# A change to a kernel

A Trainium2 kernel in raw Bass. Each change is traced through the code before it is run; then its result is given, and at the end why.

## The inputs

From the reference program:

~~~python
D_MODEL = 1024
BATCH = 1
SEQ = 1024
DEPTH = 1
POOL_WIDTH = D_MODEL // 2
POOL_WINDOWS = (2, 4, 8, 16)
POOL_GROUP = POOL_WIDTH // len(POOL_WINDOWS)
LRU_WIDTH = D_MODEL - POOL_WIDTH
LRU_HEADS = 8
LRU_HEAD_DIM = LRU_WIDTH // LRU_HEADS
CONV_WIDTH = 4
LRU_C = 8.0
MIX_WIDTH = POOL_WIDTH + LRU_WIDTH
IN_WIDTH = POOL_WIDTH + 2 * LRU_WIDTH
D_FF = ((8 * D_MODEL // 3 + 255) // 256) * 256
EPS = 1e-6
kernel_name = "hymba_pool_rglru_block"
_drawn_inputs = setup_inputs
def setup_inputs(seed: int = 0) -> dict:
    key = jax.random.key(seed)
    ks = jax.random.split(key, 24)
    f32 = jnp.float32
    def nrm(k, shape, fan_in):
        return jax.random.normal(k, shape, f32) * (fan_in ** -0.5)
    def gain(k, shape):
        return 1.0 + 0.05 * jax.random.normal(k, shape, f32)
    x = jax.random.normal(ks[0], (BATCH, SEQ, D_MODEL), f32)
    ln1_g = gain(ks[1], (DEPTH, D_MODEL))
    w_in = nrm(ks[2], (DEPTH, D_MODEL, IN_WIDTH), D_MODEL)
    pool_w = nrm(ks[3], (DEPTH, len(POOL_WINDOWS), POOL_GROUP, POOL_GROUP), POOL_GROUP)
    pool_scale = 1.0 + 0.1 * jax.random.normal(ks[4], (DEPTH, POOL_WIDTH), f32)
    conv_w = nrm(ks[5], (DEPTH, CONV_WIDTH, LRU_WIDTH), CONV_WIDTH)
    conv_b = 0.02 * jax.random.normal(ks[6], (DEPTH, LRU_WIDTH), f32)
    w_a = nrm(ks[7], (DEPTH, LRU_HEADS, LRU_HEAD_DIM, LRU_HEAD_DIM), LRU_HEAD_DIM)
    b_a = 0.02 * jax.random.normal(ks[8], (DEPTH, LRU_WIDTH), f32)
    w_i = nrm(ks[9], (DEPTH, LRU_HEADS, LRU_HEAD_DIM, LRU_HEAD_DIM), LRU_HEAD_DIM)
    b_i = 0.02 * jax.random.normal(ks[10], (DEPTH, LRU_WIDTH), f32)
    u = jax.random.uniform(ks[11], (DEPTH, LRU_WIDTH), f32, minval=0.9, maxval=0.999)
    s = u ** (1.0 / LRU_C)
    lam = jnp.log(s) - jnp.log1p(-s)
    gn_pool_g = gain(ks[12], (DEPTH, POOL_WIDTH))
    gn_lru_g = gain(ks[13], (DEPTH, LRU_WIDTH))
    w_out = nrm(ks[14], (DEPTH, MIX_WIDTH, D_MODEL), MIX_WIDTH)
    ln2_g = gain(ks[15], (DEPTH, D_MODEL))
    w_ffn_gate = nrm(ks[16], (DEPTH, D_MODEL, D_FF), D_MODEL)
    w_ffn_up = nrm(ks[17], (DEPTH, D_MODEL, D_FF), D_MODEL)
    w_ffn_down = nrm(ks[18], (DEPTH, D_FF, D_MODEL), D_FF)
    lnf_g = gain(ks[19], (D_MODEL,))
    return {"x": x, "ln1_g": ln1_g, "w_in": w_in, "pool_w": pool_w, "pool_scale": pool_scale,
            "conv_w": conv_w, "conv_b": conv_b, "w_a": w_a, "b_a": b_a, "w_i": w_i, "b_i": b_i,
            "lam": lam, "gn_pool_g": gn_pool_g, "gn_lru_g": gn_lru_g, "w_out": w_out,
            "ln2_g": ln2_g, "w_ffn_gate": w_ffn_gate, "w_ffn_up": w_ffn_up,
            "w_ffn_down": w_ffn_down, "lnf_g": lnf_g}
def setup_inputs(seed=0):
    import zlib
    import numpy as np
    out = dict(_drawn_inputs(seed))
    spreads = {}
    factors = {'b_a': 21.86, 'b_i': 8.0}
    for name, (base, spread) in spreads.items():
        noise = np.random.default_rng([zlib.crc32(name.encode()), seed]).standard_normal(out[name].shape)
        drawn = base * np.exp(spread * noise) if base else spread * noise
        out[name] = __import__('jax').numpy.asarray(drawn.astype(out[name].dtype))
    for name, factor in factors.items():
        out[name] = (out[name] * factor).astype(out[name].dtype)
    return out
~~~

## The kernel

This version passes the check below. Parts that the changes do not touch are left out, as marked.

~~~python
from contextlib import ExitStack
import concourse.bass as bass
from concourse import mybir
# ... lines 4 to 9 stand in the diff
def hymba_pool_rglru_block(nc, x, ln1_g, w_in, pool_w, pool_scale, conv_w, conv_b, w_a, b_a, w_i, b_i,
                           lam, gn_pool_g, gn_lru_g, w_out, ln2_g, w_gate, w_up, w_down, lnf_g, out):
    S, D = x.shape[1], x.shape[2]
    HALF = S // 2
    TT = S // P
    KT = D // P
    GW = pool_w.shape[1] * pool_w.shape[2]
    GT = GW // P
    TAPS = conv_w.shape[1]
    HD = w_a.shape[2]
    F = w_gate.shape[2]
    FT = F // P
    NP = FT // 2
    KH = KT // 2
    PAD = 16
    WINDOWS = (2, 4, 8, 16)
    EPS = 1e-6
    LRU_C = 8.0
    COLS = list(range(GT, 2 * GT)) + list(range(GT)) + list(range(2 * GT, 3 * GT))
    NC_IN = len(COLS)
    POOL0, GATE0 = GT, 2 * GT
    xf = x.rearrange("b s d -> (b s) d")
    outf = out.rearrange("b s d -> (b s) d")
    w_in_v = w_in[0].rearrange("(k p) n -> p k n", p=P)
    w_out_v = w_out[0].rearrange("(k p) n -> p k n", p=P)
    w_gate_v = w_gate[0].rearrange("(k p) n -> p k n", p=P)
    w_up_v = w_up[0].rearrange("(k p) n -> p k n", p=P)
    hid_ops = nc.dram_tensor("hid_ops", [NP, 7, P, HALF], F32, kind="Internal")
    with ExitStack() as ctx:
        BASE = (nc.sbuf_base + 255) // 256 * 256
        ctx.enter_context(nc.sbuf_tensor("arena", [P, 207 * 256], F32))
        def at(name, kib, shape, dt=F32):
            return nc.alloc_sbuf_tensor_at(name, shape, dt, offset=BASE + int(kib * KIB))
# ... lines 43 to 116 left out
        d_lo = [at(f"d_lo{s}", RING_H[4][s], [P, 512], F32R) for s in range(STEPS)]
        DN_AT = FREE_B21 + FREE_T3 + FREE_T1 + FREE_T4 + FREE_B22 + FREE_END[5:]
        DN_ORDER = [("11", k) for k in range(NP)] + [(b, k) for k in range(NP) for b in ("22", "12")] \
            + [("21", k) for k in range(NP)]
        dn = {bk: at(f"dn{bk[0]}_{bk[1]}", DN_AT[j], [P, 512]) for j, bk in enumerate(DN_ORDER)}
        fin_sq = at("fin_sq", 192.25, [P, D])
        g_row = at("g_row", 198.5, [P, D])
        rb = at("rb", 198.5, [P, HALF])
        diag = at("diag", 152.25, [P, HALF])
        ones_sq = at("ones_sq", 206.5, [P, P])
        ident = at("ident", 202.5, [P, P])
        vec = at("vec", 203, [P, 64])
        invp = at("invp", 203.25, [P, PAD])
        ones = at("ones", 203.375, [P, 8])
        ssq = at("ssq", 203.5, [P, 3 * TT])
        ssq_a = at("ssq_a", 203.625, [P, TT])
        var = at("var", 203.75, [P, 3 * TT])
        var_a = at("var_a", 203.875, [P, TT])
        sd = at("sd", 204, [P, 3 * TT])
        rstd = at("rstd", 204.25, [P, 3 * TT])
        tmp = at("tmp", 204.5, [P, 3 * TT])
        gvar = at("gvar", 204.75, [P, 2 * TT])
        gsd = at("gsd", 205, [P, 2 * TT])
        grstd = at("grstd", 205.25, [P, 2 * TT])
        sp = at("sp", 205.5, [P, 8, GT])
        g_rows = at("g_rows", 136.25, [KT, P])
        g_col = at("g_col", 140.25, [P, KT])
# ... lines 144 to 149 stand in the diff
            return ctx.enter_context(nc.semaphore(name))
        x_in = [sem(f"x_in{t}") for t in range(TT)]
        rows_in, grow_in, small_in = sem("rows_in"), sem("grow_in"), sem("small_in")
        g_rows_in = sem("g_rows_in")
        w_in_slot = [sem(f"w_in_slot{s}") for s in range(2)]
        w0_right_in, w2_in = sem("w0_right_in"), sem("w2_in")
        wo_in = sem("wo_in")
        gu_in = [sem(f"gu_in{s}") for s in range(2)]
        gate_1_in = sem("gate_1_in")
        hid_out = sem("hid_out")
        h_raw_in = [sem(f"h_raw_in{s}") for s in range(STEPS)]
        dn_in = {bk: sem(f"dn_in{bk[0]}_{bk[1]}") for bk in DN_ORDER if bk[0] != "12"}
        for k in range(NP):
            dn_in["12", k] = dn_in["22", k]
        stored = sem("stored")
        consts = sem("consts")
        zeroed = sem("zeroed")
        w_lo_ok = sem("w_lo_ok")
        ix_ok = sem("ix_ok")
        ssum_ok = sem("ssum_ok")
        nlo_a_ok = sem("nlo_a_ok")
        r_lo_ok = sem("r_lo_ok")
        sq_ok = sem("sq_ok")
        sd_ok = sem("sd_ok")
        n_hi_ok = sem("n_hi_ok")
        w_hi_ok = sem("w_hi_ok")
        exp_ok = sem("exp_ok")
# ... lines 177 to 200 left out
        var_ok = sem("var_ok")
# ... lines 202 to 204 left out
        clamp_ok = sem("clamp_ok")
        scan_ok = sem("scan_ok")
        d_ok = sem("d_ok")
        pool_y = sem("pool_y")
        lmul_ok = sem("lmul_ok")
        lru_y = sem("lru_y")
        ys_lo_ok, wo_lo_ok = sem("ys_lo_ok"), sem("wo_lo_ok")
        op_evac = sem("op_evac")
        nlo_b_ok = sem("nlo_b_ok")
        t_ok = sem("t_ok")
        t_lo_ok = sem("t_lo_ok")
        wsum_ok = sem("wsum_ok")
        u2_ok, u3_ok, c22_ok, c21_ok, c12_ok = (sem(n) for n in ("u2_ok", "u3_ok", "c22_ok", "c21_ok", "c12_ok"))
        hid1_ok, hid2_ok = sem("hid1_ok"), sem("hid2_ok")
        hsum_ok = sem("hsum_ok")
        h_lo_ok, d_lo_ok = sem("h_lo_ok"), sem("d_lo_ok")
        keep_ok = sem("keep_ok")
        var_a_ok, var_half_ok = sem("var_a_ok"), sem("var_half_ok")
        fin_g_ok = sem("fin_g_ok")
        dsum_ok = sem("dsum_ok")
        d_evac = sem("d_evac")
        fin_rstd_ok = sem("fin_rstd_ok")
        fin_ok = sem("fin_ok")
        vT_ok = sem("vT_ok")
        gT_ok = sem("gT_ok")
        bcast_ok = sem("bcast_ok")
        xT_ok = sem("xT_ok")
# ... lines 232 to 237 stand in the diff
        ent_ok = sem("ent_ok")
        step_ok = sem("step_ok")
        tail_ok = sem("tail_ok")
        VEC, row = {}, 0
        for name, rows in (("conv_w", TAPS * GT), ("conv_b", GT), ("b_a", GT), ("b_i", GT), ("lam", GT),
                           ("pool_scale", GT), ("gn_pool", GT), ("gn_lru", GT)):
            VEC[name] = row
            row += rows
        NROWS = row
        def v(name, j):
            return vec[:, VEC[name] + j:VEC[name] + j + 1]
        def f32(ap):
            return ap.bitcast(F32)
        def cols(c):
            return slice(c * P, (c + 1) * P)
        def half(i):
            return slice(i * HALF, (i + 1) * HALF)
        def padded(i):
            return slice(PAD + i * HALF, PAD + (i + 1) * HALF)
        ssum = [rg, ag]
        ssq_next = ig
        wo_raw = w_raw[:].rearrange("p s k n -> p (s k n)").rearrange("p (k n) -> p k n", k=GT)
        OUT = [(q, m) for q in range(2) for m in range(TT)] + [(q, m) for m in range(TT) for q in (2, 3)]
        WO_ORDER = (0, 1, 3, 2)
        def y_parts(g, m):
            if g == 0:
                return y0_hi[m][:], y0_lo[m][:]
            return y1_hi[:, :, cols(m)], y1_lo[:, :, cols(m)]
# ... lines 266 to 272 left out
        OPENS = ("M1", "M6", "M5")
# ... lines 274 to 340 left out
        UNITS = [(0, 0), (1, 0), (2, 0), (0, 1), (1, 1), (2, 1)] + [(c, i) for c in range(3, NC_IN) for i in range(2)]
# ... lines 342 to 351 left out
        U_BY_ACT = [(c, i) for c in range(NC_IN) for i in range(2) if i == 1 or not POOL0 <= c < GATE0]
# ... lines 353 to 359 left out
        def _(sp_q):
            def load_w_in(c):
# ... lines 362 to 364 left out
                sp_q.dma_start(w_tiles(c)[0], w_in_v[:, :, cols(COLS[c])])\
                    .then_inc(w2_in if c == 2 else w_in_slot[c % 2], 16)
            def load_first(b, done_):
                k = slice(KH * b, KH * (b + 1))
                sp_q.dma_start(w_raw[:, 0, k], w_in_v[:, k, cols(COLS[0])]).then_inc(done_, 16)
            def load_x(t):
                sp_q.dma_start(h[:, t, :], xf[cols(t), :]).then_inc(x_in[t], 16)
# ... lines 372 to 399 left out
            for c in range(3, NC_IN):
                load_w_in(c)
            for j, q in enumerate(WO_ORDER):
                if j == 0:
                    sp_q.wait_ge(w_hi_ok, w_count(NC_IN - 1))
                    sp_q.wait_ge(w_lo_ok, w_count(NC_IN - 1))
# ... lines 406 to 410 left out
            sp_q.wait_ge(u_first_ok, NC_IN)
            sp_q.dma_start(g_row[:], ln2_g.to_broadcast([P, D])).then_inc(grow_in, 16)
            def load_gu(f):
                for w, view in enumerate((w_gate_v, w_up_v)):
                    sp_q.dma_start(gu_raw[f % 2][:, w], view[:, :, cols(f)]).then_inc(gu_in[f % 2], 16)
# ... lines 416 to 419 left out
            sp_q.dma_start(gu_raw[1][:, 0], w_gate_v[:, :, cols(1)]).then_inc(gate_1_in, 16)
            sp_q.wait_ge(op_ok, 4 * TT)
            sp_q.dma_start(gu_raw[1][:, 1], w_up_v[:, :, cols(1)]).then_inc(gu_in[1], 16)
# ... lines 423 to 466 left out
            for j, t in enumerate(FIN_ORDER):
                if j < 4:
                    sp_q.wait_ge(fin_act_ok, j + 1)
                    sp_q.dma_start(outf[cols(t), :], h[:, t, :]).then_inc(stored, 16)
                else:
                    sp_q.wait_ge(fin_act_ok, j + 1)
                    sp_q.dma_start(outf[cols(t), 0:512], h[:, t, 0:512]).then_inc(stored, 16)
                    sp_q.wait_ge(fin_ok, j - 3)
                    sp_q.dma_start(outf[cols(t), 512:1024], h[:, t, 512:1024]).then_inc(stored, 16)
            sp_q.wait_ge(stored, 16 * (TT + 4))
        @block.gpsimd
        def _(pool):
            steps = 0
            def step(ins):
                nonlocal steps
                steps += 1
                ins.then_inc(zeroed, 1)
                pool.wait_ge(zeroed, steps)
            step(pool.memset(ident[:], 0.0))
            pool.affine_select(out=ident[:], in_=ident[:], compare_op=ALU.not_equal, fill=1.0, base=0,
                               pattern=[[-1, P]], channel_multiplier=1).then_inc(consts, 1)
            pool.memset(ones[:], 1.0).then_inc(consts, 1)
# ... lines 489 to 493 left out
            step(pool.memset(gate_w[0][:], 0.0))
            step(pool.memset(gate_w[1][:], 0.0))
            for c in range(NC_IN):
                p = c - POOL0 - 2
                if 1 <= p < GT:
                    pool.wait_ge(psq_ok, 2 * p + 2)
                    if p >= 2:
                        pool.wait_ge(ssum_ok, p - 1)
                    pool.tensor_tensor(ssum[0][:], ssum[0][:], ssq_next[:], ALU.add).then_inc(ssum_ok, 1)
            def add_lru_squares(g):
                pool.wait_ge(lsq_ok, g + 1)
                if g >= 2:
                    pool.wait_ge(ssum_ok, GT - 1 + g - 1)
                pool.tensor_tensor(ssum[1][:], ssum[1][:], ssq_next[:], ALU.add).then_inc(ssum_ok, 1)
            add_lru_squares(1)
            def nT_lo_a(m):
                pool.wait_ge(raw_ok, 2 * m + 1)
                pool.wait_ge(n_hi_ok, 2 * (TT + m) + 1)
                pool.tensor_tensor(nT_lo[:, 0:KH, cols(m)], raw[0][:, :, cols(m)], f32(nT_hi[:, 0:KH, cols(m)]),
# ... lines 513 to 518 left out
            for n in range(2 * TT):
# ... lines 520 to 522 left out
                pool.tensor_tensor(lo, y[g][:, :, cols(m)], f32(hi), ALU.subtract).then_inc(ys_lo_ok, 1)
# ... lines 524 to 536 left out
        def _(act):
# ... lines 538 to 555 left out
            def nT_hi_part(n):
                for b in range(2):
                    act.wait_ge(xT_ok, 2 * n + b + 1)
                    bank = pt_of(n)[b]
                    if n >= TT:
                        act.copy(raw[b][:, :, cols(n % TT)], bank[:].rearrange("p (k n) -> p k n", k=4))\
                            .then_inc(raw_ok, 1)
                    act.copy(nT_hi[:, 4 * b:4 * b + 4, cols(n % TT)],
# ... lines 564 to 569 left out
            def norm_sqrt(n, lo, hi):
                act.wait_ge(var_ok, n)
# ... lines 572 to 577 left out
            act.activation(early[:], ones[:], ACT.Sqrt)
            act.wait_ge(gT_ok, 1)
            act.copy(g_col[:], psum[2][:, 0:KT]).then_inc(g_col_ok, 1)
            act.wait_ge(g_col_ok, 1)
            split_first(1)
            for k in X_ORDER[0][0:4]:
                x_hi(0, k)
            split_first(0)
            for k in X_ORDER[0][4:8]:
                x_hi(0, k)
            split_w(1)
            act.wait_ge(consts, NCONST)
            x_squares(4)
            x_squares(5)
            norm_sqrt(1, *BATCHES[0])
            split_w(2)
            x_squares(6)
            x_squares(7)
            norm_sqrt(2, *BATCHES[1])
            for t in range(4):
                x_squares(t)
            norm_sqrt(3, *BATCHES[2])
            act.wait_ge(vT_ok, 1)
            act.copy(vec[:, 0:NROWS], psum[3][:, 0:NROWS]).then_inc(vec_ok, 1)
            for k in range(KT):
                x_hi(1, k)
            act.wait_ge(bcast_ok, 1)
            act.copy(rb[:], pg[0][:]).then_inc(rb_ok, 1)
            act.wait_ge(abs_ok, 1)
# ... lines 607 to 614 stand in the diff
                        act.wait_ge(xc_ok, c - 1)
                    elif c < GATE0 + 2:
                        act.wait_ge(d_ok, c - 1 - POOL0)
                    else:
                        act.wait_ge(lmul_ok, c - 1 - GATE0)
                if i == 0:
                    act.wait_ge(u_first_ok, c + 1)
                if c < POOL0:
                    if i == 0 and c == 0:
                        act.wait_ge(vec_ok, 1)
                    if i == 0 and c >= 2:
                        act.wait_ge(gates_ok, 4 * (c - 1))
                        act.wait_ge(ix_ok, c - 1)
                    if i == 0:
                        src_ = ub[c % 2][:, padded(0)]
                    else:
                        src_ = pj[u % 4][:]
                        act.copy(ub[c % 2][:, padded(i)], src_)
                    act.activation(xc[c % 2][:, half(i)], src_, ACT.Identity,
                                   bias=v("conv_b", c), scale=v("conv_w", (TAPS - 1) * GT + c)).then_inc(u_ok, 1)
                elif c < GATE0:
                    act.copy(ub[c % 2][:, padded(i)], pj[u % 4][:]).then_inc(u_ok, 1)
                else:
                    src_ = ub[c % 2][:, padded(0)] if i == 0 else pj[u % 4][:]
                    act.activation(ub[c % 2][:, padded(i)], src_, ACT.Gelu_apprx_tanh).then_inc(u_ok, 1)
            def sigmoids(j, i):
                for g, (dst, bias) in enumerate(((rg[:], "b_a"), (ig_ring[j % 2], "b_i"))):
# ... lines 642 to 659 left out
            def pool_squares(p):
                for i in range(2):
                    w = 2 * p + i
                    act.wait_ge(poolmm_ok, w + 1)
                    if w == 0:
                        act.wait_ge(a_ok, GT)
                    if w == 2:
                        act.wait_ge(scan_ok, GT)
                    if p >= 2 and i == 0:
                        act.wait_ge(ssum_ok, p - 1)
                    dst = ssum[0] if p == 0 else ssq_next
                    act.activation(dst[:, half(i)], pg[w % 2][:], ACT.Square, scale=v("pool_scale", p))\
                        .then_inc(psq_ok, 1)
            def pool_weights_hi():
                act.wait_ge(small_in, 16 * 5)
                act.wait_ge(rb_ok, 1)
                act.copy(pw_hi[:], pool_ws[:]).then_inc(pw_hi_ok, 1)
            def pool_hi(p):
                act.wait_ge(d_ok, p + 1)
                if p == 3:
                    act.wait_ge(scan_ok, GT)
                act.copy(pd_hi[p][:], xc[p % 2][:]).then_inc(pd_hi_ok, 1)
            def lru_squares(g):
                act.wait_ge(lmul_ok, g + 1)
                if g >= 1:
                    act.wait_ge(ssum_ok, GT - 1 + g - 1)
                dst = ssum[1] if g == 0 else ssq_next
                act.activation(dst[:], y[1][:, g, :], ACT.Square).then_inc(lsq_ok, 1)
            def split_wo(q):
                act.wait_ge(wo_in, 16 * (WO_ORDER.index(q) + 1))
# ... lines 690 to 696 stand in the diff
                    act.wait_ge(lmul_ok, GT)
                act.copy(wo_hi[q][:], wo_raw).then_inc(wo_hi_ok, 1)
            def group_sqrt(g):
                act.wait_ge(var_ok, NB + g + 1)
                act.activation(gsd[:, g * TT:(g + 1) * TT], gvar[:, g * TT:(g + 1) * TT], ACT.Sqrt).then_inc(sd_ok, 1)
            def y_hi_part(n):
                if n == 0:
                    act.wait_ge(proj_ok, 2 * (NC_IN - 1))
                    act.wait_ge(pool_y, 2 * GT)
                if n == 2:
                    act.wait_ge(proj_ok, 2 * NC_IN)
                g, m = n // TT, n % TT
                if n == TT:
                    act.wait_ge(lru_y, GT)
                if g == 1:
                    act.wait_ge(ys_lo_ok, m + 1)
                act.copy(y_parts(g, m)[0], y[g][:, :, cols(m)]).then_inc(ys_hi_ok, 1)
            evacuate(0, 0)
            evacuate(0, 1)
            evacuate(1, 0)
            evacuate(1, 1)
            split_w(3)
            sigmoids(0, 0)
            for c in range(2, NC_IN):
                if c == POOL0 + 1:
                    sigmoids(GT - 1, 0)
                    split_w(c + 2)
                    evacuate(c, 1)
                    sigmoids(GT - 1, 1)
                    pool_hi(0)
                    decay(GT - 1)
                    root(GT - 1)
                    continue
                if 1 <= c - 2 < GT:
                    sigmoids(c - 2, 0)
                if 0 <= c - 2 < GT:
# ... lines 733 to 745 stand in the diff
                    group_sqrt(0)
                evacuate(c, 1)
                if c == POOL0:
                    pool_weights_hi()
                if GT <= c - 2 < NC_IN - 4:
                    split_w(c + 2)
                if c - 1 >= GATE0:
                    lru_squares(c - 1 - GATE0)
                if c == NC_IN - 2:
                    split_wo(0)
            def hi_entry(n):
                f, name = ENTRIES[n]
                if name in WSUMS:
                    act.wait_ge(wsum_ok, wsum_count(f, name))
                else:
                    if f == 1:
                        act.wait_ge(gate_1_in, 16)
                    if n > 5:
                        act.wait_ge(gu_in[f % 2], gu_count(f))
                    elif f == 0:
                        act.wait_ge(gu_in[0], gu_count(0))
                if n < 4:
                    act.wait_ge(op_ok, 2 * TT)
                elif n < 7:
                    act.wait_ge(op_ok, 4 * TT)
                elif n == 7:
                    act.wait_ge(ent_ok, done(4))
# ... lines 773 to 934 left out
            for s in range(EARLY, NSTEP):
# ... lines 936 to 939 left out
                if s == 6 * NP:
                    act.activation(early[:], ones[:], ACT.Sqrt)
# ... lines 942 to 967 left out
        def _(dve):
            steps = finished = 0
            def step(ins):
                nonlocal steps
                steps += 1
                ins.then_inc(dve_step, 1)
                dve.wait_ge(dve_step, steps)
            def rsqrt(var_, sd_, out_, tmp_, ready=None):
                step(dve.reciprocal(out_, sd_))
                if out_.shape[1] == 1:
                    step(dve.scalar_tensor_tensor(out=tmp_, in0=out_, scalar=var_, in1=out_, op0=ALU.mult, op1=ALU.mult))
                else:
                    step(dve.tensor_tensor(tmp_, out_, out_, ALU.mult))
                    step(dve.tensor_tensor(tmp_, tmp_, var_, ALU.mult))
                step(dve.tensor_scalar(tmp_, tmp_, -0.5, 1.5, ALU.mult, ALU.add))
                if ready is None:
                    step(dve.tensor_tensor(out_, out_, tmp_, ALU.mult))
# ... lines 985 to 989 left out
            def variance(lo, hi):
                dve.wait_ge(sq_ok, sq_pos(hi - 1) + 1)
                dve.tensor_scalar(var[:, lo:hi], ssq[:, lo:hi], 1.0 / D, EPS, ALU.mult, ALU.add).then_inc(var_ok, 1)
# ... lines 993 to 995 left out
            def normalise(n):
                if n >= TT + 2:
                    dve.wait_ge(xT_ok, 2 * (n - 1))
                if n == TT:
                    dve.wait_ge(grow_in, 16)
                    dve.wait_ge(proj_ok, 2 * NC_IN)
# ... lines 1002 to 1046 left out
            for t in range(4):
                dve.tensor_scalar(diag[:, cols(t)], ident[:], rstd[:, t:t + 1], None, ALU.mult).then_inc(diag_ok, 1)
# ... lines 1049 to 1056 left out
            def softplus():
# ... lines 1058 to 1061 left out
                step(dve.tensor_scalar(s1, e, 2.0, None, ALU.add))
                step(dve.reciprocal(s1, s1))
                step(dve.tensor_tensor(s1, s1, e, ALU.mult))
                step(dve.tensor_tensor(s2, s1, s1, ALU.mult))
                step(dve.tensor_scalar(acc, s2, 1.0 / 19, None, ALU.mult))
                for k in range(17, 1, -2):
                    step(dve.scalar_tensor_tensor(out=acc, in0=acc, scalar=1.0 / k, in1=s2, op0=ALU.add, op1=ALU.mult))
                step(dve.scalar_tensor_tensor(out=acc, in0=acc, scalar=1.0, in1=s1, op0=ALU.add, op1=ALU.mult))
                step(dve.tensor_scalar(pos, L, -1.0, 0.0, ALU.mult, ALU.max))
                step(dve.scalar_tensor_tensor(out=acc, in0=acc, scalar=2.0, in1=pos, op0=ALU.mult, op1=ALU.add))
                dve.tensor_scalar(sp[:, 6], acc, LRU_C / 2, None, ALU.mult).then_inc(decay_ok, 1)
                dve.tensor_scalar(sp[:, 7], acc, -LRU_C, None, ALU.mult).then_inc(decay_ok, 1)
            def convolve(j):
                dve.wait_ge(u_first_ok, j + 1)
                dve.wait_ge(u_ok, u_count(j))
                for k in range(TAPS - 1):
                    off = PAD - (TAPS - 1) + k
                    ins = dve.scalar_tensor_tensor(out=xc[j % 2][:], in0=ub[j % 2][:, off:off + S],
                                                   scalar=v("conv_w", k * GT + j), in1=xc[j % 2][:],
                                                   op0=ALU.mult, op1=ALU.add)
                    if k < TAPS - 2:
                        step(ins)
                ins.then_inc(xc_ok, 1)
# ... lines 1085 to 1090 left out
            def scan(j):
                dve.wait_ge(sqrt_ok, j + 1)
                dve.wait_ge(a_ok, j + 1)
                step(dve.scalar_tensor_tensor(out=t2, in0=ag[:], scalar=1.0, in1=t2, op0=ALU.add, op1=ALU.mult))
                dve.wait_ge(ix_ok, j + 1)
                b = ig_ring[j % 2]
                step(dve.tensor_tensor(b, b, t2, ALU.mult))
                dve.tensor_tensor_scan(y[1][:, j, :], ag[:], b, 0.0, ALU.mult, ALU.add).then_inc(scan_ok, 1)
# ... lines 1099 to 1104 left out
            def window_mean(p):
                w, src = WINDOWS[p], ub[p % 2]
                dve.wait_ge(u_first_ok, POOL0 + p + 1)
                dve.wait_ge(u_ok, u_count(POOL0 + p))
# ... lines 1109 to 1111 left out
                for k in range(p + 1):
                    lag = 1 << k
                    step(dve.tensor_tensor(nxt[:, PAD:], cur[:, PAD:], cur[:, PAD - lag:PAD - lag + S], ALU.add))
                    cur, nxt, other = nxt, other, nxt
                if p >= 2:
                    dve.wait_ge(poolmm_ok, 2 * (p - 1))
                d = xc[p % 2]
                step(dve.scalar_tensor_tensor(out=d[:], in0=cur[:, PAD:], scalar=1.0 / w, in1=src[:, PAD:],
                                              op0=ALU.mult, op1=ALU.subtract))
                step(dve.scalar_tensor_tensor(out=dfix[:], in0=invp[:], scalar=1.0 / w, in1=cur[:, PAD:2 * PAD],
                                              op0=ALU.max, op1=ALU.mult))
                dve.tensor_tensor(d[:, 0:PAD], dfix[:], src[:, PAD:2 * PAD], ALU.subtract).then_inc(d_ok, 1)
            def pool_output(p):
                for i in range(2):
                    w = 2 * p + i
                    dve.wait_ge(psq_ok, w + 1)
                    dve.tensor_scalar(y[0][:, p, half(i)], pg[w % 2][:], v("pool_scale", p), v("gn_pool", p),
                                      ALU.mult, ALU.mult).then_inc(pool_y, 1)
            def gate_lru(g):
                c = GATE0 + g
                dve.wait_ge(u_ok, u_count(c))
                dve.tensor_tensor(y[1][:, g, :], y[1][:, g, :], ub[c % 2][:, PAD:], ALU.mult).then_inc(lmul_ok, 1)
            def lru_gain(g):
                dve.wait_ge(lsq_ok, g + 1)
                dve.tensor_scalar(y[1][:, g, :], y[1][:, g, :], v("gn_lru", g), None, ALU.mult).then_inc(lru_y, 1)
            def split_wo(q):
                dve.wait_ge(wo_hi_ok, WO_ORDER.index(q) + 1)
                if q == 3:
                    dve.wait_ge(proj_ok, 2 * NC_IN)
                    dve.tensor_tensor(wo_lo3[0][:], wo_raw[:, 0:2], f32(wo_hi[3][:, 0:2]), ALU.subtract)
                    dve.tensor_tensor(wo_lo3[1][:], wo_raw[:, 2:4], f32(wo_hi[3][:, 2:4]), ALU.subtract)\
# ... lines 1143 to 1152 stand in the diff
                rsqrt(gvar[:, t], gsd[:, t], grstd[:, t], tmp[:, 0:TT])
            for c in range(NC_IN):
                if c == POOL0 + 1:
                    first_half(c)
                    pool_weights_lo()
                    gate_input(GT - 1)
                    pool_lo(0)
                    clamp(GT - 1)
                    window_mean(1)
                    split_w(c + 2)
                    first_half(c + 1)
                    pool_lo(1)
                    pool_output(0)
                    scan(GT - 1)
                    split_w(c + 3)
                    continue
                if c >= 2 and c != POOL0 + 2:
                    first_half(c)
                if 0 <= c - 2 < GT:
                    clamp(c - 2)
                    gate_input(c - 2)
                    split_w(c + 2)
                    scan(c - 2)
                if c > POOL0 + 2:
                    if c - POOL0 - 2 < GT:
                        pool_output(c - POOL0 - 2)
                    if c - POOL0 - 1 < GT:
                        pool_lo(c - POOL0 - 1)
                if c < POOL0:
                    convolve(c)
                    if c == 0:
                        softplus()
                    if c == 1:
                        split_w(3)
                elif c < GATE0:
                    window_mean(c - POOL0)
                else:
                    if c == NC_IN - 1:
                        group_variance(0)
                        group_rsqrt(0)
                    gate_lru(c - GATE0)
                    if c > GATE0:
                        lru_gain(c - GATE0 - 1)
                if GT < c - 2 < NC_IN - 4:
                    split_w(c + 2)
                if c == NC_IN - 2:
                    split_wo(0)
            def add_projection(n):
                q, m = OUT[n]
                g, ch = q // 2, q % 2
                dst = h[:, m, ch * 512:(ch + 1) * 512]
                dve.wait_ge(op_ok, n + 1)
                dve.scalar_tensor_tensor(out=dst, in0=pj[n % 4][:], scalar=grstd[:, g * TT + m:g * TT + m + 1],
                                         in1=dst, op0=ALU.mult, op1=ALU.add).then_inc(op_evac, 1)
            for n in range(2 * TT):
# ... lines 1208 to 1213 stand in the diff
                if n == 7:
                    group_rsqrt(1)
                if n == TT:
                    split_wo(3)
                if n == TT + 3:
                    split_wo(2)
            def nT_lo_b(m):
                dve.wait_ge(raw_ok, 2 * m + 2)
                dve.wait_ge(n_hi_ok, 2 * (TT + m) + 2)
                dve.tensor_tensor(nT_lo[:, KH:KT, cols(m)], raw[1][:, :, cols(m)], f32(nT_hi[:, KH:KT, cols(m)]),
                                  ALU.subtract).then_inc(nlo_b_ok, 1)
            def t_part(g, half_):
                return slice(HALF * half_ + 256 * g, HALF * half_ + 256 * g + 256)
            def t_sums(g):
                s1, s2 = t_part(g, 0), t_part(g, 1)
                dve.wait_ge(nlo_a_ok, 6 + 2 * g)
                dve.wait_ge(nlo_b_ok, 6 + 2 * g)
                dve.tensor_tensor(raw[0][:, :, s1], raw[0][:, :, s2], raw[0][:, :, s1], ALU.subtract).then_inc(t_ok, 1)
                dve.wait_ge(t_ok, 3 * g + 1)
                dve.tensor_tensor(raw[0][:, :, s2], raw[1][:, :, s2], raw[0][:, :, s2], ALU.subtract).then_inc(t_ok, 1)
                dve.tensor_tensor(raw[1][:, :, s2], raw[1][:, :, s2], raw[0][:, :, s1], ALU.subtract).then_inc(t_ok, 1)
            def t4_sums():
                dve.wait_ge(t_ok, 6)
                for g in range(2):
                    s1, s2 = t_part(g, 0), t_part(g, 1)
                    dve.tensor_tensor(raw[1][:, :, s1], raw[1][:, :, s1], raw[1][:, :, s2], ALU.subtract)\
                        .then_inc(t_ok, 1)
# ... lines 1241 to 1246 left out
            def second_variance(m):
                n = TT + m
                dve.wait_ge(sq_half_ok, m + 1)
                dve.tensor_scalar(var_a[:, m:m + 1], ssq_a[:, m:m + 1], 1.0 / D, EPS, ALU.mult, ALU.add)\
# ... lines 1251 to 1253 left out
                dve.tensor_scalar(var[:, n:n + 1], ssq[:, n:n + 1], 1.0 / D, var_a[:, m:m + 1], ALU.mult, ALU.add)\
                    .then_inc(var_ok, 1)
# ... lines 1256 to 1269 left out
            def weight_sums(f, names):
                g = gu_raw[f % 2]
                a11, a12, a21, a22 = g[:, 0, 0:KH], g[:, 0, KH:KT], g[:, 1, 0:KH], g[:, 1, KH:KT]
                if "S1" in names:
# ... lines 1274 to 1278 left out
                    dve.tensor_tensor(wsum["S1"][:], a21, a22, ALU.add).then_inc(wsum_ok, 1)
# ... lines 1280 to 1307 left out
            def hidden_sums(p):
# ... lines 1309 to 1313 left out
                dve.tensor_tensor(hsum["S1"][:], a21, a22, ALU.add).then_inc(hsum_ok, 1)
# ... lines 1315 to 1337 left out
            for f in range(1, FT):
# ... lines 1339 to 1341 left out
                dve.tensor_tensor(u2[:], y_bank[:], m1[:], ALU.add).then_inc(u2_ok, 1)
# ... lines 1343 to 1349 left out
                dve.tensor_tensor(u3[:], y_bank[:], m1[:], ALU.add).then_inc(u3_ok, 1)
# ... lines 1351 to 1354 left out
                dve.tensor_tensor(u3[:], z_bank[:], u3[:], ALU.add).then_inc(c22_ok, 1)
# ... lines 1356 to 1361 left out
                dve.tensor_tensor(m1[:], y_bank[:], m1[:], ALU.add).then_inc(c21_ok, 1)
# ... lines 1363 to 1370 left out
                dve.tensor_tensor(hid[f % 2][1][:], z_bank[:], u2[:], ALU.add).then_inc(c12_ok, 1)
# ... lines 1372 to 1375 left out
            def down_sum(name, k):
# ... lines 1377 to 1380 left out
                if name == "T2":
                    dve.wait_ge(d_lo_ok, k + 1)
                    dve.wait_ge(dsum_ok, dsum_count("T3", k))
                    dve.tensor_tensor(b11, b12, b11, ALU.add).then_inc(dsum_ok, 1)
# ... lines 1385 to 1393 left out
            def add_keep():
# ... lines 1395 to 1398 left out
                dve.tensor_tensor(quad(m, th, dh), psum[m][:], quad(m, th, dh), ALU.add).then_inc(keep_ok, 1)
            def add_down(pr, m):
# ... lines 1401 to 1411 left out
                dve.tensor_tensor(dst, bank[:], dst, ALU.add).then_inc(d_evac, 1)
# ... lines 1413 to 1420 left out
            def last_variance(m):
# ... lines 1422 to 1424 left out
                dve.tensor_scalar(var[:, n:n + 1], ssq[:, n:n + 1], 1.0 / D, var_a[:, m:m + 1], ALU.mult, ALU.add)\
                    .then_inc(var_ok, 1)
# ... lines 1427 to 1431 left out
            for s in range(NSTEP):
# ... lines 1433 to 1447 left out
                if s == 5 * NP + STEPS + 4:
                    dve.wait_ge(sq_a_ok, 4)
                    dve.tensor_scalar(var_a[:, 0:4], ssq_a[:, 0:4], 1.0 / D, EPS, ALU.mult, ALU.add).then_inc(var_a_ok, 1)
# ... lines 1451 to 1468 left out
        def _(pe):
            def three_pass(bank, pairs, between=()):
                n = len(pairs)
                for k, (s_hi, s_lo, m_hi, m_lo) in enumerate(pairs):
                    pe.matmul(bank, s_lo, m_hi, start=(k == 0), stop=False)
                    pe.matmul(bank, s_hi, m_lo, start=False, stop=False)
                    ins = pe.matmul(bank, s_hi, m_hi, start=False, stop=(k == n - 1))
                    if k in between:
                        between[k]()
                return ins
            def first_transposes(t):
                pe.wait_ge(x_in[t], 16)
                for k in X_ORDER[0]:
                    if t == 0 and k == 4:
                        pe.wait_ge(g_col_ok, 1)
                    ins = pe.transpose(xt_bank(0, k)[:, cols(t)], h[:, t, cols(k)], ident[:])
                    if t == 3:
                        ins.then_inc(xT_ok, 1)
            def second_transposes(t, ks):
                pe.wait_ge(xs_ok, t - 3)
                for k in ks:
                    if k >= 4 and t == 4:
                        pe.wait_ge(n_lo_ok, x_count(1, k - 3))
                    ins = pe.transpose(xt_bank(1, k)[:, cols(t - 4)], xs[t - 4][:, cols(k)], ident[:])
                    if t == TT - 1:
                        ins.then_inc(xT_ok, 1)
            def transposes(n, xs):
                pe.wait_ge(xs_ok, n - 3)
                for b in range(2):
                    if n == TT:
                        pe.wait_ge(var_ok, NB + 2)
                    if n > TT:
                        pe.wait_ge(n_hi_ok, 2 * (n - 1) + b + 1)
                    for k in range(4):
                        ins = pe.transpose(pt_of(n)[b][:, cols(k)], xs[n % 2][:, cols(4 * b + k)], ident[:])
                    ins.then_inc(xT_ok, 1)
            def project(c, i, between=()):
# ... lines 1506 to 1517 left out
                for n, k in enumerate(X_ORDER[i]):
# ... lines 1519 to 1523 left out
                    pe.matmul(pj[u % 4][:], hi_[:, k], n_lo, start=(n == 0), stop=False)
                    pe.matmul(pj[u % 4][:], lo_[:, k], n_hi, start=False, stop=False)
                    ins = pe.matmul(pj[u % 4][:], hi_[:, k], n_hi, start=False, stop=(n == KT - 1))
                    if n in between:
                        between[n]()
                ins.then_inc(proj_ok, 1)
            def gates(j, i):
                if i == 0:
                    pe.wait_ge(xc_ok, j + 1)
                for g in range(2):
                    n = 4 * j + 2 * i + g
                    if n >= 2:
                        pe.wait_ge(gate_evac, n - 1)
                    if n == 0:
                        pe.wait_ge(vec_ok, 1)
                        pe.wait_ge(rb_ok, 1)
                        pe.wait_ge(small_in, 16 * 5)
                    pe.matmul(pg[n % 2][:], gate_w[g][:, j], xc[j % 2][:, half(i)], start=True, stop=True)\
                        .then_inc(gates_ok, 1)
            def pool_product(p):
                pe.wait_ge(pw_lo_ok, 1)
                pe.wait_ge(pd_lo_ok, p + 1)
                for i in range(2):
                    w = 2 * p + i
                    if p == 0:
                        pe.wait_ge(gate_evac, 4 * GT - 1 + i)
                    else:
                        pe.wait_ge(pool_y, w - 1)
# ... lines 1552 to 1561 stand in the diff
                if q in (0, 2):
                    pe.wait_ge(ys_lo_ok, TT * (q // 2) + m + 1)
                if m == 0:
                    pe.wait_ge(wo_lo_ok, 4 if q >= 2 else q + 1)
                if n < 4:
                    c_, i_ = UNITS[2 * NC_IN - 4 + n]
                    if i_ == 0:
                        pe.wait_ge(u_first_ok, c_ + 1)
                    else:
                        pe.wait_ge(u_ok, u_count(c_))
                else:
                    pe.wait_ge(op_evac, n - 3)
                three_pass(pj[n % 4][:], [(hi[:, k], lo[:, k], wo_hi[q][:, k], wo_low(q, k))
                                          for k in range(GT)]).then_inc(op_ok, 1)
            pe.wait_ge(consts, 1)
            pe.wait_ge(g_rows_in, 16)
            pe.transpose(psum[2][:, 0:KT], g_rows[:], ident[0:KT, 0:KT]).then_inc(gT_ok, 1)
            for t in range(4):
                first_transposes(t)
            project(0, 0)
            project(1, 0)
            def first_ks(lo, hi):
                for t in range(4, TT):
                    second_transposes(t, range(lo, hi))
            def vector_rows():
                pe.wait_ge(rows_in, 16 * 8)
                pe.transpose(psum[3][:, 0:NROWS], vrows[0:NROWS, :], ident[0:NROWS, 0:NROWS]).then_inc(vT_ok, 1)
# ... lines 1589 to 1596 left out
            for c in range(2, NC_IN):
# ... lines 1598 to 1601 left out
                if 0 <= c - POOL0 - 2 < GT:
                    pool_product(c - POOL0 - 2)
                if c == NC_IN - 1:
# ... lines 1605 to 1615 left out
            def product(bank, pairs, opens, closes):
                n = len(pairs)
                for j, (s_hi, s_lo, m_hi, m_lo) in enumerate(pairs):
                    pe.matmul(bank, s_lo, m_hi, start=(opens and j == 0), stop=False, skip_group_check=True)
                    pe.matmul(bank, s_hi, m_lo, start=False, stop=False, skip_group_check=True)
                    ins = pe.matmul(bank, s_hi, m_hi, start=False, stop=(closes and j == n - 1),
                                    skip_group_check=True)
                return ins
# ... lines 1624 to 1671 left out
            for t in range(2):
# ... lines 1673 to 1677 left out
                for w in range(2):
                    for kh in range(2):
# ... lines 1680 to 1686 left out
                        ins = product(psum[2 * t + w][:], [(*weight_tile(n, k), *b_block(f"B{kh + 1}{t + 1}", k))
                                                           for k in range(KH)], kh == 0, kh == 1)
                        if t == 1:
                            ins.then_inc(ent_ok, 1)
                    if t == 0:
                        ins.then_inc(f0_ok, 1)
# ... lines 1693 to 1696 left out
            def down_pair(s, m):
                j = s % STEPS
                return h_hi[j][:, cols(m)], h_lo[j][:, cols(m)], d_hi[j][:], d_lo[j][:]
            for i, pr in enumerate(PRODUCTS):
                set_ = 4 if CHAIN[pr] == 1 else 0
                for k in range(NP):
# ... lines 1703 to 1707 left out
                    for m in range(4):
# ... lines 1709 to 1723 left out
                        ins = product(psum[set_ + m][:], [down_pair(s, m)], pr in OPENS and k == 0,
                                      pr in ("M2", "M4") and k == NP - 1)
                    ins.then_inc(step_ok, 1)
# ... lines 1727 to 1745 left out
~~~

## The check

Each version is built for the chip and then run in the instruction-level simulator with its race detector on. The run must end, and the outputs must be finite and agree with the reference within bounds. A version can fail by a data race, a semaphore race, a deadlock, NaN or inf, wrong values, a read of memory that it has not written, or a refusal by the build. The simulator fills memory that was never written with NaN and refuses most reads of bytes that still belong to an earlier tile. The race detector takes semaphore waits and drains, with what follows from them, as order. Queue order serves between TensorE's matmuls and transposes, except in the row-tile case below; on another engine it does not order a compute instruction's write after an earlier compute instruction's read, whatever the distance. It also counts as data races, when nothing orders them, two engines on one PSUM bank and 32-partition quadrant, reads included; two matmuls from different row tiles of one tiling mode into one bank and quadrant; and two Pool instructions in which different Q7 cores both read or both write the same 16 partitions, the cores being counted from each operand's start partition. A wait on an engine's compute instruction covers its earlier compute instructions. Most reads of SBUF or PSUM bytes last written under another tensor's name are refused, padding included.

## Change 1, to the kernel above

~~~diff
--- before.py
+++ after.py
@@ -4,6 +4,7 @@
 F32 = mybir.dt.float32
 F32R = mybir.dt.float32r
 ALU = mybir.AluOpType
+AX = mybir.AxisListType
 ACT = mybir.ActivationFunctionType
 P = 128
 KIB = 1024
@@ -144,6 +145,10 @@
         dfix = at("dfix", 205.75, [P, PAD])
         early = at("early", 205.875, [P, 8])
         vrows = at("vrows", 206, [P, P])
+        qsum = [at(f"qsum{g}", 206 + 0.125 * g, [P, 4 * TT]) for g in range(2)]
+        own = at("own", 206.25, [P, TT, 4])
+        picked = at("picked", 206.375, [P, TT, 4])
+        add_quads = at("add_quads", 206.5, [P, P])
         psum = [ctx.enter_context(nc.psum_tensor(f"bank{b}", [P, 512], F32)) for b in range(8)]
         pj, pg, pt = psum[0:4], psum[4:6], psum[6:8]
         def sem(name):
@@ -232,6 +237,7 @@
         proj_ok = sem("proj_ok")
         gates_ok = sem("gates_ok")
         poolmm_ok = sem("poolmm_ok")
+        qsum_ok = sem("qsum_ok")
         ss_ok = sem("ss_ok")
         op_ok = sem("op_ok")
         f0_ok = sem("f0_ok")
@@ -607,8 +613,6 @@
             act.activation(sp[:, 1], sp[:, 0], ACT.Exp, scale=-1.0).then_inc(exp_ok, 1)
             def evacuate(c, i):
                 u = position(c, i)
-                if POOL0 <= c < GATE0 and i == 0:
-                    return
                 act.wait_ge(proj_ok, u + 1)
                 if i == (1 if POOL0 <= c < GATE0 else 0) and c >= 2:
                     if c < POOL0 + 2:
@@ -690,7 +694,7 @@
                 if q == 0:
                     act.wait_ge(poolmm_ok, 2 * GT)
                 elif q == 1:
-                    act.wait_ge(ss_ok, 2)
+                    act.wait_ge(qsum_ok, 2)
                 elif q == 2:
                     act.wait_ge(op_ok, TT)
                 else:
@@ -733,13 +737,16 @@
                     split_w(c + 2)
                     sigmoids(c - 2, 1)
                     decay(c - 2)
-                evacuate(c, 0)
+                if c < POOL0:
+                    evacuate(c, 0)
                 if 0 <= c - 2 < GT:
                     root(c - 2)
                 if 0 <= c - POOL0 - 2 < GT:
                     pool_squares(c - POOL0 - 2)
                 if 0 <= c - POOL0 - 1 < GT:
                     pool_hi(c - POOL0 - 1)
+                if c >= GATE0:
+                    evacuate(c, 0)
                 if c == NC_IN - 1:
                     y_hi_part(0)
                     y_hi_part(1)
@@ -1143,10 +1150,23 @@
                         .then_inc(wo_lo_ok, 1)
                 else:
                     dve.tensor_tensor(wo_lo[q % 2][:], wo_raw, f32(wo_hi[q][:]), ALU.subtract).then_inc(wo_lo_ok, 1)
+            def quadrant_matrices():
+                for b in range(4):
+                    dve.tensor_reduce(add_quads[:, 32 * b:32 * b + 32], ident[:].rearrange("p (q i) -> p i q", q=4),
+                                      AX.X, ALU.add)
+                for m in range(TT):
+                    ins = dve.tensor_reduce(own[:, m], ident[:].rearrange("p (b i) -> p b i", b=4), AX.X, ALU.add)
+                step(ins)
+                step(dve.tensor_scalar(own[:], own[:], 1.0 / GW, None, ALU.mult))
+            def quadrant_sums(g):
+                dve.wait_ge(ssum_ok, (GT - 1) * (g + 1))
+                dve.tensor_reduce(qsum[g][:], ssum[g][:].rearrange("p (n i) -> p n i", i=32), AX.X, ALU.add,
+                                  apply_transpose=True).then_inc(qsum_ok, 1)
             def group_variance(g):
                 dve.wait_ge(ss_ok, g + 1)
-                dve.tensor_scalar(gvar[:, g * TT:(g + 1) * TT], pt[g][:, 0:TT], 1.0 / GW, EPS, ALU.mult, ALU.add)\
-                    .then_inc(var_ok, 1)
+                step(dve.scalar_tensor_tensor(out=picked[:], in0=pt[g][:, 0:4 * TT].rearrange("p (m b) -> p m b", b=4),
+                                              scalar=EPS * GW, in1=own[:], op0=ALU.add, op1=ALU.mult))
+                dve.tensor_reduce(gvar[:, g * TT:(g + 1) * TT], picked[:], AX.X, ALU.add).then_inc(var_ok, 1)
             def group_rsqrt(g):
                 dve.wait_ge(sd_ok, NB + g + 1)
                 t = slice(g * TT, (g + 1) * TT)
@@ -1208,6 +1228,8 @@
                 if n == 1:
                     lru_gain(GT - 1)
                 add_projection(n)
+                if n == 3:
+                    quadrant_sums(1)
                 if n == 5:
                     split_wo(1)
                     group_variance(1)
@@ -1552,10 +1574,8 @@
                     three_pass(pg[w % 2][:], [(pw_hi[:, p], pw_lo[:, p], pd_hi[p][:, half(i)],
                                                pd_lo[p % 2][:, half(i)])]).then_inc(poolmm_ok, 1)
             def group_sums(g):
-                pe.wait_ge(ssum_ok, (GT - 1) * (g + 1))
-                for m in range(TT):
-                    ins = pe.matmul(pt[g][:, m:m + 1], ssum[g][:, cols(m)], ones[:, 0:1], start=True, stop=True)
-                ins.then_inc(ss_ok, 1)
+                pe.wait_ge(qsum_ok, g + 1)
+                pe.matmul(pt[g][:, 0:4 * TT], add_quads[:], qsum[g][:], start=True, stop=True).then_inc(ss_ok, 1)
             def project_out(n):
                 q, m = OUT[n]
                 hi, lo = y_parts(q // 2, m)
~~~

### Trace

1. The diff in order.
 - The `AX` alias is added.
 - Four SBUF tensors are added: `qsum0`/`qsum1` at 206 and 206.125 KiB, `own` at 206.25, `picked` at 206.375, `add_quads` at 206.5.
 - Semaphore `qsum_ok` is added.
 - `evacuate` loses its early return for the pool columns with i == 0.
 - ACT's `split_wo(1)` waits on `qsum_ok` at 2 instead of `ss_ok` at 2.
 - ACT's loop calls `evacuate(c, 0)` at the old place only for c < POOL0, and later for c >= GATE0.
 - DVE gains `quadrant_matrices` and `quadrant_sums`; `group_variance` now reads `pt[g][:, 0:4*TT]`, `own` and `picked`.
 - DVE's loop over n gains `quadrant_sums(1)` at n == 3.
 - PE's `group_sums` becomes one matmul of `add_quads` with `qsum[g]` into `pt[g]`, behind `qsum_ok`.

2. Constants: D = S = 1024, P = 128, so TT = 8. The pool width is 512, so GT = 4. COLS has 12 entries, so NC_IN = 12, POOL0 = 4, GATE0 = 8.

3. Do the new tensors fit? `qsum[g]` is [P, 32] fp32, 128 bytes or 0.125 KiB; `own` and `picked` are 8*4*4 = 128 bytes each. They fill 206 to 206.5 exactly, the bytes of `vrows` (512 bytes). `add_quads` is 512 bytes, 206.5 to 207, the bytes of `ones_sq`. The arena is 207*256*4 bytes = 207 KiB, and `add_quads` ends 207 KiB above `BASE`, where `ones_sq` already ended. `vrows` is read by PE's `vector_rows` transpose, and ACT's `vec_ok` copy waits on `vT_ok`. The uses of `ones_sq` are left out, so its order against `add_quads` cannot be settled.

4. Does removing the early return double an evacuation? In ACT's loop, c = 2, 3 call `evacuate(c, 0)` at the first place, c = 4, 6, 7 call neither, c = 5 takes `continue` before both, and c = 8 to 11 call the second. Columns 0 and 1 are called explicitly ahead of the loop. So pool columns still get only `evacuate(c, 1)`, and the dropped guard is replaced by the call conditions.

5. Does moving the gate columns' i == 0 evacuation behind `pool_squares` and `pool_hi` form a cycle? At c = 8 ACT now first runs `pool_squares(2)`, which waits for `poolmm_ok` at 5 and 6, and `pool_hi(3)`, which waits for `d_ok` at 4. The latter comes from DVE's `window_mean(3)` at c = 7, one trip earlier. `pool_product(2)` on PE needs `pd_lo_ok` and `pool_y`, the latter from `pool_output(1)` at c = 7 on DVE, which needs `psq_ok` of p = 1, already issued by ACT. PE's place for `project` in that trip lies in left-out lines, so this is settled only as far as printed: none of these printed waits needs the moved Gelu.

6. Who increments `qsum_ok`? The sole line is in `quadrant_sums`: `apply_transpose=True).then_inc(qsum_ok, 1)`. One call adds 1. The waits are `pe.wait_ge(qsum_ok, g + 1)`, that is 1 for g = 0 and 2 for g = 1, and ACT's `act.wait_ge(qsum_ok, 2)`. Two calls are thus needed, one with g = 0.

7. Where are the calls? The diff adds `quadrant_sums(1)` under `if n == 3:` and no other. The DVE column loop is printed whole; its last trip, c = 11, reads `group_variance(0)`, `group_rsqrt(0)`, `gate_lru(3)`, `lru_gain(2)`, and no earlier trip has `quadrant_sums(0)`. Could a left-out line hold it? Those lines are unchanged, and the earlier version has no such function. The hunk offsets also agree: +7 before the DVE functions, 20 after, 22 after n == 3, and the PE hunk starts at 1552 and 1574, a difference of 22. No hunk is missing between them. The same holds for `quadrant_matrices()`: it is defined and never called.

8. Running it for c = 11. DVE enters `group_variance(0)` and stops at `dve.wait_ge(ss_ok, 1)`. The printed increment of `ss_ok` is the matmul in `group_sums`, behind `pe.wait_ge(qsum_ok, g + 1)`, at least 1. `qsum_ok` is 0 here. The only instruction that raises it, `quadrant_sums(1)`, lies on DVE's own queue after four `add_projection` calls, past the column loop. The Trainium skill's architecture page says each engine has its own instruction stream and program counter and synchronizes only through semaphores, so DVE cannot reach the later instruction while it is stopped. DVE waits on PE, and PE on DVE.

9. Does anything else free it? The old `group_sums` waited on `ssum_ok` at 3, raised by Pool's three adds for p = 1, 2, 3; that wait now sits in `quadrant_sums`, so Pool no longer releases PE. Meanwhile ACT reaches `group_sqrt(0)` and waits for `var_ok` at NB + 1, which the stopped `group_variance(0)` would have raised. Even if DVE were somehow past it, `qsum_ok` would reach 1 at most, and the waits for 2 in ACT's `split_wo(1)` and PE's `group_sums(1)` could never be met.

10. What of the unwritten tensors? `add_quads` and `own` have no writer, since `quadrant_matrices` is not called. Their readers are the PE matmul, behind `qsum_ok`, and the `scalar_tensor_tensor` in `group_variance`, behind `ss_ok`. Neither wait is met, so these reads of unwritten tensors do not execute.

11. Is the new reduce legal in shape? `ssum[g]` [P, 1024] viewed as (n i) with i = 32 gives 32 groups and an output of [P, 32], which matches `qsum`. The Trainium skill gives VectorE a 32x32 transpose but does not say whether a reduce may carry it, so a build refusal stays a small possibility. Only `quadrant_sums(1)` is emitted.

12. Weighing: the missing g = 0 call stops DVE at c = 11 on every schedule, ahead of the reads of unwritten `own` and `add_quads`. The moved evacuation shows no printed fault. The forecast is a deadlock between DVE at `ss_ok` and PE at `qsum_ok`, with ACT held behind them.

Verdict before the run: it deadlocks (chance of passing: 3 in 100).

### Result

The version deadlocked.

~~~text
DeadlockException: Deadlock detected!
simulate(): machine quiescent with 50 timeline(s) still parked — deadlock:
  core 0 I-1275: parked on SemWait { wait: SyncWait { sync_type: semaphore, id: 204, ant_name: Some("var_ok"), wait_mode: sem_ge_imm, wait_value: Some(4), wait_reg: None }, receive_overhead_ns: 8 }
  core 0 I-3101: parked on SemWait { wait: SyncWait { sync_type: semaphore, id: 247, ant_name: Some("ss_ok"), wait_mode: sem_ge_imm, wait_value: Some(1), wait_reg: None }, receive_overhead_ns: 7 }
  core 0 I-314: parked on SemWait { wait: SyncWait { sync_type: semaphore, id: 190, ant_name: Some("wo_hi_ok"), wait_mode: sem_ge_imm, wait_value: Some(2), wait_reg: None }, receive_overhead_ns: 0 }
[cut]
~~~

## Trying a fix

Steps 7 and 8 found it. I-3101 parked on `ss_ok` at 1 fits `group_variance(0)`; I-1275 on `var_ok` at 4 fits ACT's `group_sqrt(0)`, three batches plus one. The message is cut. A repair must call `quadrant_matrices()` and `quadrant_sums(0)` before that wait.

~~~diff
--- before.py
+++ after.py
@@ -1208,4 +1208,7 @@
                     window_mean(c - POOL0)
                 else:
+                    if c == NC_IN - 2:
+                        quadrant_matrices()
+                        quadrant_sums(0)
                     if c == NC_IN - 1:
                         group_variance(0)
~~~

At c = 10 the third `ssum_ok` needs only squares that `pool_output(3)` already awaited, so DVE passes and `qsum_ok` reaches 1, later 2. The `vT_ok` and `bcast_ok` waits on ACT precede the overlays of `vrows` and, if no left-out line reads it later, `ones_sq`. Remaining risks are that left-out use, the transposing reduce's semantics, and whether PE's `group_sums(1)` comes after the fourth projection product. None looks likely to fail. Chance of passing: 82 in 100.

The patched version passed the check.

The run confirms that the two calls end the deadlock, and that the left-out uses of `ones_sq`, the transposing reduce and PE's place for `group_sums(1)` raise no fault in the check; the patched version was not run on a chip. The patch cures the fault and gives up no part of the change. Trip 9, behind `pool_output(3)`, would be another place. "three batches plus one" rests on the left-out NB.

## Why change 1 failed

The deciding rule is in the code: a wait whose increment stands behind it in a cycle never ends. Before the change, `group_sums` waited on `ssum_ok`, which Pool raises on its own queue, so VectorE could stop at `ss_ok` without holding up its own release.

A chip would hang too; the Trainium skill's page on hangs names unsatisfiable semaphore waits as a cause (not run).

The trace in hindsight. The forecast was right, and by the true cause. Steps 7 and 8 decided it. One count is false: step 1 says four SBUF tensors are added, but it names five, since `qsum0` and `qsum1` are two. Step 7's list of trip 11 also leaves out `first_half(11)`, which comes first; neither slip touches the cause.

The second fault, in steps 7 and 10, was the uncalled `quadrant_matrices`; the patched version calls it. Steps 3 and 5 rested partly on left-out lines, for `ones_sq` and for PE's `project`. The passing run, which differs from the failing version only by the added calls, settles both for the check, and step 11's doubt about the transposing reduce as well.

To carry over. When a change puts a new semaphore between two engines through helper functions, count the calls of each helper per argument, and check that the call raising the semaphore precedes, on its own queue, any wait that depends on it.
